# A change to a kernel

A Trainium2 kernel in raw Bass. Each change is traced through the code before it is run; then its result is given, and at the end why.

## The inputs

From the reference program:

~~~python
D_MODEL = 1024
BATCH = 1
SEQ = 512
DEPTH = 1
CHUNK = 64
D_MIX = D_MODEL
HEAD_DIM = 64
N_HEADS_A = 8
N_HEADS_B = 8
D_A = N_HEADS_A * HEAD_DIM
D_B = N_HEADS_B * HEAD_DIM
SG_BLOCK = 128
Q_BLOCK = 128
D_FF = 2816
CONV_W = 3
EPS = 1e-6
D_IN = 2 * D_A + 3 * D_B + N_HEADS_B
D_MIX_2 = D_MODEL
DN_WIDTH = D_MIX_2 // 2
DN_HEAD_K = 128
DN_HEAD_V = 128
DN_HEADS = DN_WIDTH // DN_HEAD_V
CONV_WIDTH = 4
DF_WIDTH = D_MIX_2 - DN_WIDTH
DF_HEAD_QK = 64
DF_HEAD_V = 2 * DF_HEAD_QK
DF_HEADS = DF_WIDTH // DF_HEAD_V
DN_QK = DN_HEADS * DN_HEAD_K
DN_V = DN_HEADS * DN_HEAD_V
DF_QK = DF_HEADS * 2 * DF_HEAD_QK
DF_V = DF_HEADS * DF_HEAD_V
COL_SIZES = (DN_QK, DN_QK, DN_V, DN_V, DN_HEADS, DN_HEADS, DF_QK, DF_QK, DF_V, DF_V)
IN_COLS = sum(COL_SIZES)
COL_OFFSETS = tuple(int(o) for o in np.cumsum(COL_SIZES)[:-1])
_drawn_inputs = setup_inputs
def setup_inputs(seed=0):
    out = dict(first_inputs(seed))
    for name, value in second_inputs(seed + 1).items():
        if name != "x":
            out[name + "_2"] = value
    return out
def setup_inputs(seed=0):
    import zlib
    import numpy as np
    out = dict(_drawn_inputs(seed))
    spreads = {}
    factors = {'norm_mix_g': 2.924,
     'sg_ln_g': 7.09,
     'norm_ffn_g': 4.031,
     'b_conv': 3.631,
     'dn_out_gain_2': 2.917,
     'q_gain_2': 7.882,
     'k_gain_2': 7.853,
     'lambda_q1_2': 6.177,
     'lambda_k1_2': 8.0,
     'df_out_gain_2': 3.71}
    for name, (base, spread) in spreads.items():
        noise = np.random.default_rng([zlib.crc32(name.encode()), seed]).standard_normal(out[name].shape)
        drawn = base * np.exp(spread * noise) if base else spread * noise
        out[name] = __import__('jax').numpy.asarray(drawn.astype(out[name].dtype))
    for name, factor in factors.items():
        out[name] = (out[name] * factor).astype(out[name].dtype)
    return out
~~~

## The kernel

This version passes the check below. Parts that the changes do not touch are left out, as marked.

~~~python
from contextlib import ExitStack
import numpy as np
import concourse.bass as bass
from concourse import mybir
F32 = mybir.dt.float32
F32R = mybir.dt.float32r
ALU = mybir.AluOpType
ACT = mybir.ActivationFunctionType
AX_X = mybir.AxisListType.X
P = 128
T = 512
D = 1024
KC = D // P
# ... lines 14 to 22 left out
U_VB = 0
# ... lines 24 to 36 left out
RING = 4
# ... lines 38 to 52 left out
C_GMIX, C_GFFN, C_GFIN, C_GN2 = (_cols(KC) for _ in range(4))
# ... lines 54 to 57 left out
C_FB, C_ALOG, C_DTB, C_DNG, C_QG, C_KG, C_DFG = (_cols(1) for _ in range(7))
C_LAM = _cols(4)
NPAR = _at
K_ID, K_ONE, K_HALF, K_CAUSAL, K_GNEG, K_LV = 0, 128, 256, 384, 896, 1024
# ... lines 62 to 73 left out
def _attention(heads, score="A", weigh="D", turn="B", attend="C", ahead=None):
    slots = []
    for n in range(NB * heads + 3):
        slot = []
        if 1 <= n <= NB * heads:
            slot.append((weigh, n - 1))
        if n < NB * heads:
            slot.append((score, n))
        if ahead and n % NB == 2 and n // NB + 1 < heads:
            slot.append((ahead, n // NB + 1))
        values = [(attend, (n - 6) // NB)] if n >= 6 and (n - 6) % NB == 0 else []
        turned = [(turn, n - 2)] if 2 <= n < NB * heads + 2 else []
        slots.append(slot + (values + turned if ahead else turned + values))
    return slots
def _flat(slots):
    return [x for slot in slots for x in slot]
# ... lines 90 to 138 left out
def _ring(order):
    out = []
    for what, n in order:
        if what == "kqv" and n:
            out.append(("ring", U_KQV + n + RING - 1))
        out.append((what, n))
        if what in ("qk", "u") and n[1] == 1:
            out.append(("ring", U_QK + MIX1_UNITS.index((what, n[0])) + RING - 1))
        elif what == "gate" and n == 2:
            out.append(("ring", U_WO + RING - 1))
        elif what == "wo" and n in (3, 5):
            out.append(("ring", U_WO + RING + n // 4))
        elif what == "ba":
            out.append(("ring", U_KQV + RING - 1))
        elif what == "dfv" and n % 2 == 1:
            out.append(("ring", U_DFV + n // 2 + RING - 1))
        elif what == "dfqk" and n[0] < 8 and n[1] == 1:
            out.append(("ring", U_DFQK + n[0] + RING - 1))
        elif what == "z" and n[1] == 1:
            out.append(("ring", U_Z + n[0] + RING - 1))
        elif what == "w2" and n == 0:
            out.append(("ring", U_WO2 + RING - 1))
# ... lines 161 to 175 left out
PALL = P * NB * (NB + 1) // 2
def build(nc, x_t, wstream, params, consts, sgw_t, sgb, out_t):
    with ExitStack() as ctx:
        here = [16512]
        def place(name, shape, dt, at=None):
            size = 4 * int(np.prod(shape[1:]))
            if at is None:
                at = here[0]
                here[0] += (size + 31) // 32 * 32
            return nc.alloc_sbuf_tensor_at(name, shape, dt, offset=at)
        def sem(name):
            return ctx.enter_context(nc.semaphore(name))
        X_AT = here[0]
        X = place("X", [P, KC, T], F32)
        GH = place("GH", [P, KC, T], F32R)
        GL = place("GL", [P, KC, T], F32R)
        RAW_AT = here[0]
        RAW = place("RAW", [P, RING, 1024], F32)
        LO = place("LO", [P, RING, 1024], F32R, RAW_AT)
# ... lines 195 to 201 stand in the diff
        KB = 1024
        MT = place("MT", [P, 8, T], F32, arena)
        KT1 = place("KT1", [P, 4, T], F32, arena + 16 * KB)
        VB = place("VB", [P, NB, 512], F32, arena + 24 * KB)
        P1 = place("P1", [P, 2, PALL], F32, arena + 32 * KB)
        PT1 = place("PT1", [P, NB, T], F32, arena + 42 * KB)
        NCB = place("NCB", [P, 2, T], F32, arena + 50 * KB)
        NCD = place("NCD", [P, 2, T], F32, arena + 54 * KB)
        FR = place("FR", [P, 3, T], F32, arena + 58 * KB)
        FRP = place("FRP", [P, 2, T], F32R, arena + 58 * KB)
        SGW = place("SGW", [P, 8, P], F32, arena + 64 * KB)
        SGB = place("SGB", [P, 4, P], F32, arena + 68 * KB)
        VA = place("VA", [P, NB, 512], F32, arena + 70 * KB)
        SQV = place("SQV", [P, NB, 512], F32, arena + 78 * KB)
        MH = place("MH", [P, KC, T], F32R, arena + 64 * KB)
        ML = place("ML", [P, KC, T], F32R, arena + 80 * KB)
        AH = place("AH", [P, NFF, T], F32R, arena)
        AL = place("AL", [P, NFF, T], F32R, arena + 44 * KB)
        AB = place("AB", [P, 2, T + 2], F32, arena + 88 * KB)
# ... lines 221 to 260 left out
        PS = [ctx.enter_context(nc.psum_tensor(f"bank{b}", [P, 512], F32)) for b in range(8)]
        EPSC = SM[:, 0:4]
# ... lines 263 to 268 left out
        S1 = SM[:, 62:64]
# ... lines 270 to 276 left out
        IDENT, ONES, HALF = (CON[:, c:c + P] for c in (K_ID, K_ONE, K_HALF))
        CAUSAL = CON[:, K_CAUSAL:K_CAUSAL + 512]
        GNEG = CON[:, K_GNEG:K_GNEG + P]
        def level_mask(l):
            return CON[:, K_LV + P * l:K_LV + P * (l + 1)]
        def par(c, n=1, p0=0, p1=P):
            return PAR[p0:p1, c:c + n]
        def heads(ap):
            return ap.rearrange("p (h c) -> p h c", h=4)
        x_landed = [sem(f"x_landed{k}") for k in range(KC)]
        par_landed, con_landed, masks_landed = sem("par_landed"), sem("con_landed"), sem("masks_landed")
        sg_landed = sem("sg_landed")
        w_landed = [sem(f"w_landed{s}") for s in range(RING)]
        hi_landed = [sem(f"hi_landed{s}") for s in range(RING)]
        unit_split, unit_done = sem("unit_split"), sem("unit_done")
        stored, x_spilled = sem("stored"), sem("x_spilled")
        sq_made, sq_added, ss_made = sem("sq_made"), sem("sq_added"), sem("ss_made")
        sqb_made, sqb_added, gg_made = sem("sqb_made"), sem("sqb_added"), sem("gg_made")
        r1_root, r1_made, r1_mm, ms_made = sem("r1_root"), sem("r1_made"), sem("r1_mm"), sem("ms_made")
        mh_made, ml_made = sem("mh_made"), sem("ml_made")
        fh_made, fl_made = sem("fh_made"), sem("fl_made")
        rms_made, rcol_made, rb_mm, rb_ready = sem("rms_made"), sem("rcol_made"), sem("rb_mm"), sem("rb_ready")
# ... lines 299 to 305 stand in the diff
        sgw_masked = sem("sgw_masked")
        idr_made, negc_high, negc_split = sem("idr_made"), sem("negc_high"), sem("negc_split")
        g_high, g_split = sem("g_high"), sem("g_split")
        f_made, f_log, negc_ready = sem("f_made"), sem("f_log"), sem("negc_ready")
        gelu_made = sem("gelu_made")
        ncb_mm, ncb_made = sem("ncb_mm"), sem("ncb_made")
        s_made, max_made, exp_made, p_ready = (sem(n) for n in ("s_made", "max_made", "exp_made", "p_ready"))
        pt_mm, pt_freed, pv_made, attended = (sem(n) for n in ("pt_mm", "pt_freed", "pv_made", "attended"))
        gate_mm, gated = sem("gate_mm"), sem("gated")
        conv_started, conv_made = sem("conv_started"), sem("conv_made")
        silu_ff, ff_made, ah_made, al_made = (sem(n) for n in ("silu_ff", "ff_made", "ah_made", "al_made"))
        down_done, wo_done = sem("down_done"), sem("wo_done")
        lam_prod, lam_mm, lam_exp, lam_made = (sem(n) for n in ("lam_prod", "lam_mm", "lam_exp", "lam_made"))
        ba_v, ba_a = sem("ba_v"), sem("ba_a")
        cv_a, cv_v, cv_s = sem("cv_a"), sem("cv_v"), sem("cv_s")
        cols_mm, cols_made, gcb_mm, gcb_made = (sem(n) for n in ("cols_mm", "cols_made", "gcb_mm", "gcb_made"))
        dfv_freed = sem("dfv_freed")
        l2_sq, l2_mm, l2_rt, l2_rc, l2_bc, l2_made = (
            sem(n) for n in ("l2_sq", "l2_mm", "l2_rt", "l2_rc", "l2_bc", "l2_made"))
# ... lines 325 to 330 left out
        u_mm, w_mm, uw_made = sem("u_mm"), sem("w_mm"), sem("uw_made")
        st_made, ws_mm, vn_made, ot_mm, kv_mm, od_made = (
            sem(n) for n in ("st_made", "ws_mm", "vn_made", "ot_mm", "kv_mm", "od_made"))
        ds_mm, dmax, dexp, dw_made = (sem(n) for n in ("ds_mm", "dmax", "dexp", "dw_made"))
        dpt_mm, dpt_freed, dpv_mm, dpv_freed = (sem(n) for n in ("dpt_mm", "dpt_freed", "dpv_mm", "dpv_freed"))
        silu_z = sem("silu_z")
        o_sq, o_mm, o_rt, o_rc, o_bc, o_made = (sem(n) for n in ("o_sq", "o_mm", "o_rt", "o_rc", "o_bc", "o_made"))
        def bank_of(g):
            return PS[g % 2]
        def up_bank(g):
            return PS[g % 4]
        def turn_of(what, n):
            return MIX1_UNITS.index((what, n))
        def out_bank(m):
            return PS[(G_WO2 % 2, 1 - G_WO2 % 2, 6, 7)[m % 4]]
        def out_tile(t):
            return (DQ, QT)[t // 4][:, t % 4, :]
        block = ctx.enter_context(nc.Block())
        @block.sync
# ... lines 350 to 362 stand in the diff
                    sp.dma_start(RAW[:, s, :],
                                 wstream[bass.ds(2 * i + s // 2, 1), :, 1024 * (s % 2):1024 * (s % 2 + 1)]
                                 .rearrange("o p n -> p (o n)")).then_inc(w_landed[s], 16)
            for m in range(KC):
                sp.wait_ge(gemm_freed, G_WO2 + m + 1)
                sp.dma_start(out_t[P * m:P * (m + 1), :], XR[:, m, :]).then_inc(stored, 16)
# ... lines 369 to 377 stand in the diff
                    pool.dma_start(HI[:, s, :],
                                   wstream[bass.ds(2 * i + s // 2, 1), :, 1024 * (s % 2):1024 * (s % 2 + 1)]
                                   .rearrange("o p n -> p (o n)")).then_inc(hi_landed[s], 16)
        @block.tensor
        def _(pe):
            def three(out, w, x, k, first, last, flip=False):
                (wh, wl), (xh, xl) = w, x
                for n, (a, b) in enumerate(((wh, xh), (wh, xl), (wl, xh))):
                    if flip:
                        a, b = b, a
                    mm = pe.matmul(out, a, b, start=(first and n == 0), stop=(last and n == 2))
                return mm
            def ring(u, blk, n=P):
                s = u % RING
                return HI[:, s, n * blk:n * (blk + 1)], LO[:, s, n * blk:n * (blk + 1)]
            def product(u, g, made, m0, high=GH, low=GL, ks=range(KC), out=None):
                pe.wait_ge(unit_split, u + 1)
                if g >= 2 and out is None:
                    pe.wait_ge(gemm_freed, g - 1)
                if out is None:
                    out = bank_of(g)
                for k in ks:
                    pe.wait_ge(made, m0 + k + 1)
                    mm = three(out[:, :], ring(u, k), (high[:, k, :], low[:, k, :]), k, k == 0, k == KC - 1)
                if k == KC - 1:
                    mm.then_inc(unit_done, 1)
            def product_out(m, ks):
                if m < 2:
                    pe.wait_ge(gemm_freed, G_WO2 + m - 1)
                elif m < 4:
                    pe.wait_ge(vn_made, 8)
                    pe.wait_ge(st_made, 9)
                else:
                    pe.wait_ge(gemm_freed, G_WO2 + m - 3)
                if ks[0] == 0:
                    product(U_WO2 + m, G_WO2 + m, fl_made, 0, FH, FL, range(4), out_bank(m))
                if ks[-1] == KC - 1:
                    product(U_WO2 + m, G_WO2 + m, gl_made, 3 * KC - 4, GH, GL, range(4, KC), out_bank(m))
# ... lines 416 to 422 stand in the diff
                            pe.wait_ge(*last_bank)
                        mm = three(PS[banks[b]][:, :], ring(u, k % 2, 512),
                                   (GH[:, k, P * b:P * (b + 1)], GL[:, k, P * b:P * (b + 1)]),
                                   k, k == 0, k == KC - 1, flip=True)
                    if k % 2 == 1:
                        mm.then_inc(unit_done, 1)
            def token_sums(out, src, groups=ONES[:, 0:1]):
                n = groups.shape[1]
                for b in range(NB):
                    mm = pe.matmul(out[:, n * b:n * (b + 1)], src[:, P * b:P * (b + 1)], groups, start=True, stop=True)
                return mm
            def over_rows(out, column):
                for b in range(NB):
                    mm = pe.matmul(out[:, P * b:P * (b + 1)], column(b), IDENT, start=True, stop=True)
                return mm
            def sum_squares(n):
                pe.wait_ge(sq_added, KC * (n + 1))
                token_sums(PS[7], ACC).then_inc(ss_made, 1)
# ... lines 441 to 448 stand in the diff
            spread_rms(0, PS[2])
            pe.wait_ge(va_freed, 2)
            product(U_F, G_F, gl_made, 0)
            def product_mixed(k):
                if k == 0:
                    pe.wait_ge(gated, 4)
                    pe.wait_ge(exp_made, 32)
                u = U_WO + k // 2
                pe.wait_ge(unit_split, u + 1)
                pe.wait_ge(ml_made, k + 1)
                for m in range(4):
                    mm = three(PS[m][:, :], ring(u, 4 * (k % 2) + m), (MH[:, k, :], ML[:, k, :]), k,
                               k == 0, k == KC - 1)
                    if k == KC - 1 and m < 3:
                        mm.then_inc(wo_done, 1)
                if k % 2 == 1:
                    mm.then_inc(unit_done, 1)
            def one_row(out, rows, h, parts):
                for n in range(2):
                    mm = pe.matmul(out[:, :], IDR[0:rows, h:h + 1].to_broadcast([rows, P]), parts[0:rows, n, :],
                                   start=(n == 0), stop=(n == 1))
                return mm
            def spread_decay(h):
                pe.wait_ge(negc_split, 1)
                if h >= 1:
                    pe.wait_ge(ncb_made, h)
                else:
                    pe.wait_ge(va_freed, 4)
                one_row(PS[7], 8, h, FRP).then_inc(ncb_mm, 1)
            def scores(n):
                h, i = n // NB, n % NB
# ... lines 480 to 487 left out
            def turn(n):
# ... lines 489 to 517 left out
            for what, n in MIX1_ORDER:
# ... lines 519 to 525 left out
                elif what == "B":
                    turn(n)
# ... lines 528 to 530 left out
                    gate(n)
                elif what == "wo":
                    product_mixed(n)
            pe.wait_ge(ncb_made, 8)
            pe.wait_ge(attended, 4)
            for m in range(4, KC):
                product(U_WO + m, G_WO + m, ml_made, 0, MH, ML, out=PS[m])
            def product_up(q, ks):
                pe.wait_ge(gemm_freed, G_WO + 4)
                product(U_UP + q, G_UP + q, gl_made, KC, ks=ks, out=up_bank(G_UP + q))
            product_up(0, range(KC - 1))
            product_up(1, range(2))
            sum_squares(1)
            product_up(1, range(2, KC - 1))
            spread_rms(1)
            product_up(0, (KC - 1,))
            product_up(1, (KC - 1,))
            for q in (2, 3):
                product_up(q, range(KC))
            with pe.Fori(1, NFF // 2) as i:
                for q in range(4):
                    u, g = U_UP + q, G_UP + q
                    pe.wait_ge(unit_split, 4 * i + (u + 1))
                    pe.wait_ge(gemm_freed, 4 * i + (g - 3))
                    for k in range(KC):
                        mm = three(up_bank(g)[:, :], ring(u, k), (GH[:, k, :], GL[:, k, :]), k, k == 0, k == KC - 1)
                    mm.then_inc(unit_done, 1)
            for m in range(KC):
                pe.wait_ge(gemm_freed, G_DN + m - (1 if m else 3))
                for c in range(NFF):
                    n = NFF * m + c
                    u = U_DN + n // 8
                    if n % 8 == 0:
                        pe.wait_ge(unit_split, u + 1)
                    if m == 0:
                        pe.wait_ge(al_made, c + 1)
                    mm = three(bank_of(G_DN + m)[:, :], ring(u, n % 8), (AH[:, c, :], AL[:, c, :]), c,
                               c == 0, c == NFF - 1)
                    if n % 8 == 7:
                        mm.then_inc(unit_done, 1)
                    elif c == NFF - 1:
                        mm.then_inc(down_done, 1)
            def lam():
                pe.wait_ge(lam_prod, 1)
                pe.matmul(PS[2][:, 0:2], ONES[0:64, :], LP[0:64, :], start=True, stop=True).then_inc(lam_mm, 1)
            def spread_row(h):
                one_row(PS[(2, 3, 7, 2)[h]], 4, h, RSP).then_inc(gcb_mm, 1)
            def rows_to_columns():
                pe.wait_ge(ba_a, 7)
                for b in range(NB):
                    mm = pe.transpose(PS[4][:, P * b:P * (b + 1)], RS[:, P * b:P * (b + 1)], IDENT)
                mm.then_inc(cols_mm, 1)
                pe.wait_ge(rb_ready, 3)
                pe.wait_ge(lam_exp, 1)
                pe.wait_ge(g_split, 1)
                for h in range(3):
# ... lines 587 to 602 left out
            def blk(b):
                return slice(P * b, P * (b + 1))
# ... lines 605 to 734 left out
            for what, n in MIX2_ORDER:
# ... lines 736 to 758 left out
                elif what == "dfv":
# ... lines 760 to 763 left out
                    product_tokens(U_DFV, (0, 1, 6, 7), 2 * KC, (n,))
# ... lines 765 to 794 left out
                elif what == "A":
                    df_scores(n)
                elif what == "B":
                    df_turn(n)
                elif what == "C":
                    df_attend(n)
                elif what == "z":
                    n, part = n
                    if n == 0:
                        pe.wait_ge(dexp, 32)
                    product(U_Z + n, G_Z + n, gl_made, 2 * KC, ks=range(2 * part, 2 * part + 2))
                elif what == "os":
                    out_sums(n)
                elif what == "og":
                    spread_out(n)
                elif what == "w2":
                    product_out(n, range(4))
            for m in range(KC):
                product_out(m, range(4 if m < 4 else 0, KC))
# ... lines 814 to 822 stand in the diff
                act.activation(SQ[:, 0, :], X[:, k, :], ACT.Square).then_inc(sq_made, 1)
            def root(n):
                act.wait_ge(ss_made, n + 1)
                act.activation(RCOL, PS[7][:, 0:NB], ACT.Sqrt, scale=1.0 / D, bias=EPSC[:, 0:1])\
                   .then_inc(rms_made, 1)
            def keep_rms(n, bank=PS[7]):
                act.wait_ge(rb_mm, n + 1)
                act.activation(RB[:, :], bank[:, :], ACT.Copy).then_inc(rb_ready, 1)
            def high(src, k, gain=None):
                act.activation(GH[:, k, :], src, ACT.Copy, scale=1.0 if gain is None else gain)\
                   .then_inc(gh_made, 1)
# ... lines 834 to 839 stand in the diff
            for e in range(2):
                act.dma_start(SGB[64 * e:64 * e + 64, :, :],
                              sgb[:, e, :].unsqueeze(0).to_broadcast([64, 4, P])).then_inc(sg_landed, 16)
            root(0)
            act.wait_ge(rcol_made, 1)
            act.wait_ge(unit_done, U_VB + 4)
            for b in range(NB):
                act.activation(VB[:, b, :], PS[2 + b][:, :], ACT.Copy, scale=RCOL[:, b:b + 1]).then_inc(vb_freed, 1)
            act.wait_ge(unit_done, U_VA + 4)
            for b, bank in enumerate((0, 1, 6, 7)):
                act.activation(VA[:, b, :], PS[bank][:, :], ACT.Gelu, scale=RCOL[:, b:b + 1]).then_inc(va_freed, 1)
                if b == 1:
                    keep_rms(0, PS[2])
            act.wait_ge(f_made, 1)
            act.activation(FR[0:8, 1, :], FR[0:8, 0, :], ACT.Abs).then_inc(f_log, 1)
            act.wait_ge(f_log, 1)
            act.activation(FR[0:8, 1, :], FR[0:8, 1, :], ACT.Exp, scale=-1.0).then_inc(f_log, 1)
            act.wait_ge(f_log, 2)
            act.activation(FR[0:8, 1, :], FR[0:8, 1, :], ACT.Ln, bias=EPSC[0:8, 3:4]).then_inc(f_log, 1)
            act.activation(IDR[:, :], IDENT[:, 0:8], ACT.Copy).then_inc(idr_made, 1)
            act.wait_ge(negc_ready, 1)
            act.activation(FRP[0:8, 0, :], FR[0:8, 2, :], ACT.Copy).then_inc(negc_high, 1)
            for what, h in MIX1_ORDER:
# ... lines 863 to 866 left out
                elif what == "ln" and n == (1, NB - 1):
                    act.wait_ge(ln_summed, NB)
                    act.activation(LNV, LNV, ACT.Sqrt, scale=1.0 / HD, bias=EPSC[:, 0:1]).then_inc(ln_root, 1)
                elif what == "K":
# ... lines 871 to 873 left out
                    act.activation(NCB[:, h % 2, :], PS[7][:, :], ACT.Copy).then_inc(ncb_made, 1)
# ... lines 875 to 883 left out
                elif what == "B":
# ... lines 885 to 888 left out
                    act.activation(PT1[:, 0:i + 1, P * i:P * (i + 1)],
                                   PS[4 + n % 2][:, 0:P * (i + 1)].rearrange("p (j c) -> p j c", c=P),
                                   ACT.Copy).then_inc(pt_freed, 1)
# ... lines 892 to 895 left out
                elif what == "split":
# ... lines 897 to 900 left out
                    act.activation(MH[:, h, :], MT[:, h, :], ACT.Copy).then_inc(mh_made, 1)
# ... lines 902 to 913 left out
            def high_value(t, tt):
                act.wait_ge(ff_made, t + 1)
                act.activation(AH[:, bass.ds(t, 1), :], PR[:, tt:tt + 1, :], ACT.Copy).then_inc(ah_made, 1)
# ... lines 917 to 939 left out
            act.activation(R1C, PS[7][:, 0:NB], ACT.Sqrt, scale=1.0 / D, bias=EPSC[:, 0:1]).then_inc(r1_root, 1)
            act.wait_ge(ms_made, 1)
            act.activation(RCOL, SS2C, ACT.Sqrt, scale=1.0 / D, bias=EPSC[:, 0:1]).then_inc(rms_made, 1)
            act.wait_ge(rb_mm, 3)
            act.activation(RB[:, :], PS[7][:, :], ACT.Copy).then_inc(rb_ready, 1)
            def rows(stage):
                if stage == 0:
# ... lines 947 to 952 left out
                    act.activation(R2[0:4, :], R2[0:4, :], ACT.Ln, bias=EPSC[0:4, 3:4]).then_inc(ba_a, 1)
                else:
# ... lines 955 to 959 left out
                    act.activation(RSP[0:4, 0, :], RS[0:4, :], ACT.Copy).then_inc(g_high, 1)
            def tile_of(t):
                return (KT, QT, VT)[t // 4][:, t % 4, :]
            for what, n in MIX2_ORDER:
# ... lines 964 to 968 left out
                elif what == "kqv":
                    act.wait_ge(gemm_freed, G_KQV + n + 1)
                    act.activation(tile_of(n), CB[:, n % 2, 3:T + 3], ACT.Copy,
# ... lines 972 to 979 left out
                elif what in ("cols", "cols3"):
                    for h in range(3) if what == "cols" else (3,):
                        act.wait_ge(gcb_mm, h + 1)
                        act.activation(EG[:, h, :], PS[(2, 3, 7, 2)[h]][:, :], ACT.Copy).then_inc(gcb_made, 1)
# ... lines 984 to 987 left out
                elif what == "dfv" and n == KC - 1:
                    act.wait_ge(rcol_made, 3)
                    act.wait_ge(unit_done, U_DFV + 4)
                    for b, bank in enumerate((0, 1, 6, 7)):
                        act.activation(DV[:, b, :], PS[bank][:, :], ACT.Copy, scale=RCOL[:, b:b + 1])\
                           .then_inc(dfv_freed, 1)
                elif what == "l2r":
                    act.wait_ge(l2_mm, 4 * n + 4)
                    act.activation(L2C[:, 4 * n:4 * n + 4, :],
                                   PS[5][:, 16 * n:16 * n + 16].rearrange("p (t b) -> p t b", b=NB), ACT.Sqrt,
                                   scale=1.0 if n == 0 else 128.0,
                                   bias=EPSC[:, 0:1] if n == 0 else EPSC[:, 1:2]).then_inc(l2_rt, 1)
                elif what == "dfqk":
# ... lines 1001 to 1011 left out
                    elif part == 2:
# ... lines 1013 to 1015 left out
                        act.activation(QNR[:, :], bank_of(G_DFQK + m)[:, :], ACT.Sqrt,
                                       scale=1.0 if m % 2 == 0 else 1.0 / HD,
                                       bias=EPSC[:, 2:3] if m % 2 == 0 else EPSC[:, 0:1]).then_inc(qn_rt, 1)
# ... lines 1019 to 1023 left out
                elif what == "X":
                    b, l = n
                    act.wait_ge(xt_mm, step(b, l) + 1)
                    act.activation(XT[:, b % 2, :, :], heads(PS[3 + 2 * (b % 2)][:, :]), ACT.Copy)\
                       .then_inc(xt_made, 1)
                elif what == "W":
                    act.wait_ge(u_mm, n + 1)
                    act.activation(VT[:, :, P * n:P * (n + 1)], heads(PS[2 + 2 * (n % 2)][:, :]), ACT.Copy)\
                       .then_inc(uw_made, 1)
                    act.wait_ge(w_mm, n + 1)
                    act.activation(KT[:, :, P * n:P * (n + 1)], heads(PS[3 + 2 * (n % 2)][:, :]), ACT.Copy)\
                       .then_inc(uw_made, 1)
                elif what == "sb" and n % 2 == 1:
                    act.wait_ge(ot_mm, n + 1)
                    act.activation(QT[:, :, CH * (n - 1):CH * (n + 1)], heads(PS[2][:, :]), ACT.Copy)\
# ... lines 1039 to 1051 left out
                elif what == "B":
# ... lines 1053 to 1056 left out
                    act.activation(PT2[:, 0:i + 1, P * i:P * (i + 1)],
                                   PS[6][:, 0:P * (i + 1)].rearrange("p (j c) -> p j c", c=P),
                                   ACT.Copy).then_inc(dpt_freed, 1)
                elif what == "C":
                    act.wait_ge(dpv_mm, n + 1)
                    act.activation(DQ[:, n, :], PS[7][:, :], ACT.Copy).then_inc(dpv_freed, 1)
# ... lines 1063 to 1075 left out
                elif what == "or":
                    tiles = slice(4 * n, 4 * n + 4)
                    act.wait_ge(o_mm, tiles.stop)
                    act.activation(OC[:, tiles, :], PS[5][:, NB * tiles.start:NB * tiles.stop]
                                   .rearrange("p (t b) -> p t b", b=NB), ACT.Sqrt,
                                   scale=1.0 / P, bias=EPSC[:, 0:1]).then_inc(o_rt, 1)
                elif what == "oh":
                    act.wait_ge(o_made, n + 1)
                    if n < 4:
                        act.wait_ge(dpv_mm, 4)
                        act.wait_ge(dw_made, 16)
                        act.activation(FH[:, n, :], out_tile(n), ACT.Copy).then_inc(fh_made, 1)
                    else:
                        act.wait_ge(unit_done, U_WO2)
                        high(out_tile(n), n)
                    act.dma_start(XR[:, n, :], out_t[P * n:P * (n + 1), :]).then_inc(x_landed[n], 16)
        @block.vector
        def _(dve):
            chain = [0]
            def then(ins):
                chain[0] += 1
                ins.then_inc(v_chain, 1)
                dve.wait_ge(v_chain, chain[0])
# ... lines 1099 to 1105 stand in the diff
                    dve.tensor_tensor(GL[:, k, :], src, GH[:, k, :].bitcast(F32), ALU.subtract).then_inc(gl_made, 1)
                else:
                    dve.scalar_tensor_tensor(GL[:, k, :], src, gain, GH[:, k, :].bitcast(F32),
                                             ALU.mult, ALU.subtract).then_inc(gl_made, 1)
            def add_square(n, k):
                dve.wait_ge(sq_made, KC * n + k + 1)
                if k == 0:
                    if n:
                        dve.wait_ge(ss_made, n)
                    dve.tensor_copy(ACC, SQ[:, 0, :]).then_inc(sq_added, 1)
                else:
                    dve.wait_ge(sq_added, KC * n + k)
                    dve.tensor_tensor(ACC, ACC, SQ[:, 0, :], ALU.add).then_inc(sq_added, 1)
            def invert_rms(n):
                dve.wait_ge(rms_made, n + 1)
                dve.reciprocal(RCOL, RCOL).then_inc(rcol_made, 1)
                dve.wait_ge(rb_ready, n + 1)
            def evacuate(g, unit, out, rows=P):
                dve.wait_ge(unit_done, unit + 1)
# ... lines 1125 to 1138 stand in the diff
            dve.wait_ge(rms_made, 1)
            dve.reciprocal(RCOL, RCOL).then_inc(rcol_made, 1)
            for u in range(U_F, U_F + 4):
                ring_low(u)
            dve.wait_ge(masks_landed, 16)
            dve.wait_ge(sg_landed, 48)
            dve.memset(SGW[64:128, :, 0:64], 0.0).then_inc(sgw_masked, 1)
            def over_group(col):
                return col.unsqueeze(2).to_broadcast([P, 8, HD])
            def layer_norm(stage, b):
                groups = VA[:, b, :].rearrange("p (h d) -> p h d", d=HD)
                mean, deviation = LNS[:, 8 * b:8 * b + 8], LNV[:, 8 * b:8 * b + 8]
                if stage == 0:
                    dve.wait_ge(va_freed, b + 1)
                    then(dve.tensor_reduce(mean, groups, AX_X, ALU.add))
                    then(dve.tensor_scalar(mean, mean, 1.0 / HD, None, ALU.mult))
                    dve.tensor_tensor(groups, groups, over_group(mean), ALU.subtract).then_inc(ln_centered, 1)
                elif stage == 1:
                    dve.wait_ge(ln_squared, b + 1)
# ... lines 1158 to 1174 left out
            dve.tensor_tensor(FRP[0:8, 1, :], FR[0:8, 2, :], FRP[0:8, 0, :].bitcast(F32), ALU.subtract)\
# ... lines 1176 to 1195 left out
            for what, n in MIX1_ORDER:
                if what == "ring":
                    ring_low(n)
                elif what in ("qk", "u") and n[1] == 3:
                    n = n[0]
                    unit, g = U_QK + turn_of(what, n), G_QK + turn_of(what, n)
                    if what == "qk" and n % 2 == 0:
                        dve.wait_ge(unit_done, unit + 1)
                        dve.scalar_tensor_tensor(MT[:, 4 + n // 2, :], bank_of(g)[:, :], HD ** -0.5, RB[:, :],
# ... lines 1205 to 1228 left out
                elif what == "split":
                    dve.wait_ge(mh_made, n + 1)
                    dve.tensor_tensor(ML[:, n, :], MT[:, n, :], MH[:, n, :].bitcast(F32), ALU.subtract)\
# ... lines 1232 to 1234 left out
                    dve.wait_ge(wo_done, m + 1)
                else:
                    dve.wait_ge(unit_done, U_WO + m + 1)
                dve.tensor_tensor(X[:, m, :], X[:, m, :], PS[m][:, :], ALU.add).then_inc(gemm_freed, 1)
            for m in range(4):
                add_mixed(m)
            for m in range(KC):
                if m >= 4:
                    add_mixed(m)
                dve.wait_ge(gemm_freed, G_WO + m + 1)
                low(X[:, m, :], m, 1, par(C_GFFN + m))
                add_square(1, m)
                if m in (0, 2):
                    ring_low(U_WO + 6 + m // 2)
                elif 4 <= m < 7:
                    ring_low(U_UP + m - 4)
            invert_rms(1)
            then(dve.memset(AB[:, :, 0:2], 0.0))
            c0 = chain[0]
# ... lines 1254 to 1261 stand in the diff
                t = 2 * i + tt
                dve.wait_ge(unit_done, 2 * t + (U_UP + gv + 1))
                dve.tensor_tensor(AB[:, gv, 2:T + 2], up_bank(G_UP + 2 * tt + gv)[:, :], RB[:, :], ALU.mult)\
                   .then_inc(gemm_freed, 1)
            def convolved(i, tt, gv):
                t = 2 * i + tt
                dve.wait_ge(gemm_freed, 2 * t + (G_UP + gv + 1))
                dve.wait_ge(conv_started, 2 * t + (gv + 1))
                dve.scalar_tensor_tensor(YC[:, gv, :], AB[:, gv, 1:T + 1],
                                         PAR[:, bass.ds(6 * t + (C_FCW + 3 * gv + 1), 1)], YC[:, gv, :],
                                         ALU.mult, ALU.add).then_inc(v_chain, 1)
                dve.wait_ge(v_chain, 2 * t + (c0 + gv + 1))
                dve.scalar_tensor_tensor(YC[:, gv, :], AB[:, gv, 0:T],
                                         PAR[:, bass.ds(6 * t + (C_FCW + 3 * gv), 1)], YC[:, gv, :],
                                         ALU.mult, ALU.add).then_inc(conv_made, 1)
            def gated_value(i, tt):
                t = 2 * i + tt
                dve.wait_ge(silu_ff, t + 1)
                dve.wait_ge(conv_made, 2 * t + 2)
                dve.tensor_tensor(PR[:, tt, :], YC[:, 0, :], YC[:, 1, :], ALU.mult).then_inc(ff_made, 1)
            def low_value(t, tt):
                dve.wait_ge(ff_made, t + 1)
                dve.wait_ge(ah_made, t + 1)
                dve.tensor_tensor(AL[:, bass.ds(t, 1), :], PR[:, tt:tt + 1, :], AH[:, bass.ds(t, 1), :].bitcast(F32),
                                  ALU.subtract).then_inc(al_made, 1)
# ... lines 1287 to 1302 left out
            ring_low(U_DN + RING - 1)
            ring_low(U_DN + RING)
# ... lines 1305 to 1307 left out
            for m in range(KC):
                for u in range(U_DN + NFF * m // 8, U_DN + NFF * (m + 1) // 8):
                    if U_DN < u < U_BA - 1:
                        ring_low(u + RING)
# ... lines 1312 to 1325 left out
            ring_low(U_BA - 1 + RING)
# ... lines 1327 to 1335 left out
            def rows(stage):
# ... lines 1337 to 1339 left out
                else:
# ... lines 1341 to 1351 left out
                    dve.tensor_tensor(R1[0:4, :].rearrange("p (c n) -> p c n", n=CH),
                                      rows_by_chunk[:, :, CH - 1:CH].to_broadcast([4, T // CH, CH]),
                                      rows_by_chunk, ALU.subtract).then_inc(ba_v, 1)
# ... lines 1355 to 1358 left out
            def block_decays(b):
                dve.wait_ge(gcb_made, 4)
                dve.wait_ge(cols_made, 1)
                then(dve.tensor_tensor(AQK[:, b, :, :], EG[:, :, P * b:P * (b + 1)], over_head(COLS[:, b, 0, :]),
                                       ALU.subtract))
# ... lines 1364 to 1372 left out
            def block_inputs(b):
                s = b % 2
                A, B = (heads(PS[n + 2 * s][:, :]) for n in (2, 3))
                cols = slice(P * b, P * (b + 1))
# ... lines 1377 to 1383 left out
            def masked_y(b, l):
# ... lines 1385 to 1390 left out
                if l == 0:
                    dve.wait_ge(ym_made, step(b, l) + 1)
                    dve.tensor_tensor(XI[:, b % 2, :, :], IDENT.unsqueeze(1).to_broadcast([P, 4, P]),
                                      YM[:, b % 2, :, :], ALU.subtract).then_inc(xi_made, 1)
            def next_inverse(b, l):
                dve.wait_ge(z_mm, (b // 2) * 2 * (LEVELS - 1) + 2 * (l - 1) + b % 2 + 1)
                dve.wait_ge(xi_made, step(b, l - 1) + 1)
                dve.tensor_tensor(XI[:, b % 2, :, :], XI[:, b % 2, :, :], heads(PS[3 + 2 * (b % 2)][:, :]),
                                  ALU.subtract).then_inc(xi_made, 1)
# ... lines 1400 to 1410 left out
            def difference(n):
# ... lines 1412 to 1418 left out
                then(dve.tensor_scalar(S1[:, 0:1], rc[:, 1:2], NEGLAM, None, ALU.mult))
                dve.scalar_tensor_tensor(p, PB[:, 0:w], S1[:, 0:1], p, ALU.mult, ALU.add).then_inc(dw_made, 1)
            for what, n in MIX2_ORDER:
                if what == "ring":
                    ring_low(n)
                elif what == "scalars":
                    dve.wait_ge(g_high, 1)
                    dve.tensor_tensor(RSP[0:4, 1, :], RS[0:4, :], RSP[0:4, 0, :].bitcast(F32), ALU.subtract)\
                       .then_inc(g_split, 1)
                    dve.wait_ge(lam_exp, 1)
                    dve.scalar_tensor_tensor(NEGLAM, LE[:, 1:2], -LAMBDA_INIT, LE[:, 0:1],
                                             ALU.add, ALU.subtract).then_inc(lam_made, 1)
# ... lines 1431 to 1468 left out
                elif what == "dfqk":
                    n, part = n
                    if n >= 1 and part >= 2:
                        half = slice(256 * (part - 2), 256 * (part - 1))
                        dve.wait_ge(qn_rt, n)
                        dve.reciprocal(QNR[:, half], QNR[:, half]).then_inc(qn_rc, 1)
# ... lines 1475 to 1488 left out
                elif what == "sa":
# ... lines 1490 to 1493 left out
                    dve.tensor_tensor(new, new, heads(PS[6][r:r + 64, :]), ALU.subtract).then_inc(vn_made, 1)
# ... lines 1495 to 1513 left out
                elif what == "or":
                    tiles = slice(4 * n, 4 * n + 4)
# ... lines 1516 to 1525 left out
                elif what == "ol":
                    dve.wait_ge(o_made, n + 1)
                    if n < 4:
                        dve.wait_ge(fh_made, n + 1)
                        dve.tensor_tensor(FL[:, n, :], out_tile(n), FH[:, n, :].bitcast(F32), ALU.subtract)\
                           .then_inc(fl_made, 1)
                    else:
                        dve.wait_ge(gh_made, 3 * KC + n - 3)
                        dve.tensor_tensor(GL[:, n, :], out_tile(n), GH[:, n, :].bitcast(F32), ALU.subtract)\
                           .then_inc(gl_made, 1)
            for m in range(KC):
# ... lines 1537 to 1539 left out
                if m < KC - RING:
                    ring_low(U_WO2 + RING + m)
def _constants():
# ... lines 1543 to 1547 left out
    con[:, K_CAUSAL + 384:K_CAUSAL + 512] = np.where(i[None, :] <= i[:, None], 0.0, NEG)
# ... lines 1549 to 1559 left out
def _padded(parts):
    out = np.zeros((D, P), np.float32)
    for at, w in parts:
        out[:, at:at + w.shape[1]] = w
# ... lines 1564 to 1584 left out
def _parameters(i):
    p = np.zeros((P, NPAR), np.float32)
    def columns(at, v):
        v = v.reshape(-1, P).T
        p[:, at:at + v.shape[1]] = v
# ... lines 1590 to 1609 left out
def kernel(**inputs):
# ... lines 1611 to 1613 left out
    arrays = {
        "x_t": np.ascontiguousarray(i["x"][0].T),
        "wstream": _stream(i),
        "params": _parameters(i),
        "consts": _constants(),
# ... lines 1619 to 1627 left out
~~~

## The check

Each version is built for the chip and then run in the instruction-level simulator with its race detector on. The run must end, and the outputs must be finite and agree with the reference within bounds. A version can fail by a data race, a semaphore race, a deadlock, NaN or inf, wrong values, a read of memory that it has not written, or a refusal by the build. The simulator fills memory that was never written with NaN and refuses most reads of bytes that still belong to an earlier tile.

## Change 1, to the kernel above

~~~diff
--- before.py
+++ after.py
@@ -195,7 +195,9 @@
         HI = place("HI", [P, RING, 1024], F32R)
         CON = place("CON", [P, NCON], F32)
         PAR = place("PAR", [P, NPAR], F32)
+        RB_AT = here[0]
         RB = place("RB", [P, T], F32)
+        ZERO = place("ZERO", [P, T], F32R, RB_AT)
         SM = place("SM", [P, 320], F32)
         IDR = place("IDR", [P, 8], F32R)
         arena = here[0]
@@ -299,7 +301,8 @@
         gh_made, gl_made, x_updated = sem("gh_made"), sem("gl_made"), sem("x_updated")
         gemm_freed = sem("gemm_freed")
         v_chain = sem("v_chain")
-        eps_made = sem("eps_made")
+        eps_made, zero_made = sem("eps_made"), sem("zero_made")
+        first_high, first_half = sem("first_high"), sem("first_half")
         vb_freed, va_freed = sem("vb_freed"), sem("va_freed")
         ln_centered, ln_squared, ln_summed, ln_root, vn_ready = (
             sem(n) for n in ("ln_centered", "ln_squared", "ln_summed", "ln_root", "vn_ready"))
@@ -350,13 +353,17 @@
         def _(sp):
             def load_x(k):
                 sp.dma_start(X[:, k, :], x_t[P * k:P * (k + 1), :]).then_inc(x_landed[k], 16)
+            def load_half(u, half):
+                at = 1024 * (u % 2) + 512 * half
+                sp.dma_start(RAW[:, u, 512 * half:512 * (half + 1)], wstream[u // 2, :, at:at + 512])\
+                  .then_inc(w_landed[u], 16)
             load_x(0)
-            for u in range(RING):
-                sp.dma_start(RAW[:, u, :], wstream[u // 2, :, 1024 * (u % 2):1024 * (u % 2 + 1)])\
-                  .then_inc(w_landed[u], 16)
-                load_x(2 * u + 1)
-                if u < 3:
-                    load_x(2 * u + 2)
+            for k in range(KC):
+                load_half(k // 2, k % 2)
+                if k + 1 < KC:
+                    load_x(k + 1)
+                if k == 3:
+                    sp.dma_start(CON[:, 0:K_CAUSAL], consts[:, 0:K_CAUSAL]).then_inc(con_landed, 16)
             with sp.Fori(1, UNITS // 4) as i:
                 for s in range(RING):
                     sp.wait_ge(unit_done, 4 * i + (s - RING + 1))
@@ -369,9 +376,7 @@
             sp.wait_ge(stored, 16 * KC)
         @block.gpsimd
         def _(pool):
-            for u in range(RING):
-                pool.dma_start(HI[:, u, :], wstream[u // 2, :, 1024 * (u % 2):1024 * (u % 2 + 1)])\
-                    .then_inc(hi_landed[u], 16)
+            pool.memset(RB[:, :], 0.0).then_inc(zero_made, 1)
             with pool.Fori(1, UNITS // 4) as i:
                 for s in range(RING):
                     pool.wait_ge(unit_done, 4 * i + (s - RING + 1))
@@ -416,7 +421,10 @@
             def product_tokens(u0, banks, m0, kks=range(KC), last_bank=None):
                 for k in kks:
                     u = u0 + k // 2
-                    pe.wait_ge(unit_split, u + 1)
+                    if u < RING:
+                        pe.wait_ge(first_half, k + 1)
+                    else:
+                        pe.wait_ge(unit_split, u + 1)
                     pe.wait_ge(gl_made, m0 + k + 1)
                     for b in range(NB):
                         if last_bank and k == 0 and b == NB - 1:
@@ -441,8 +449,11 @@
             def spread_rms(n, bank=PS[7]):
                 pe.wait_ge(rcol_made, n + 1)
                 over_rows(bank, lambda b: RCOL[:, b:b + 1].to_broadcast([P, P])).then_inc(rb_mm, 1)
+            pe.wait_ge(zero_made, 1)
+            for _ in range(12):
+                pe.matmul(PS[6][:, :], ZERO[:, 0:P], ZERO[:, :], start=True, stop=True)
+            product_tokens(U_VB, (2, 3, 4, 5), 0)
             pe.wait_ge(con_landed, 16)
-            product_tokens(U_VB, (2, 3, 4, 5), 0)
             sum_squares(0)
             product_tokens(U_VA, (0, 1, 6, 7), 0, last_bank=(rms_made, 1))
             pe.wait_ge(vb_freed, 1)
@@ -814,9 +825,9 @@
         @block.scalar
         def _(act):
             act.dma_start(PAR[:, :], params).then_inc(par_landed, 16)
-            act.dma_start(CON[:, 0:K_CAUSAL], consts[:, 0:K_CAUSAL]).then_inc(con_landed, 16)
+            act.wait_ge(eps_made, 4)
+            act.activation(S1, EPSC[:, 0:2], ACT.Copy)
             act.wait_ge(par_landed, 16)
-            act.wait_ge(eps_made, 4)
             def square_tile(n, k):
                 if KC * n + k >= 1:
                     act.wait_ge(sq_added, KC * n + k)
@@ -834,6 +845,9 @@
             for k in range(KC):
                 act.wait_ge(x_landed[k], 16)
                 high(X[:, k, :], k, par(C_GMIX + k))
+                half = slice(512 * (k % 2), 512 * (k % 2 + 1))
+                act.wait_ge(w_landed[k // 2], 16 * (k % 2 + 1))
+                act.activation(HI[:, k // 2, half], RAW[:, k // 2, half], ACT.Copy).then_inc(first_high, 1)
                 square_tile(0, k)
             act.dma_start(CON[:, K_CAUSAL:NCON], consts[:, K_CAUSAL:NCON]).then_inc(masks_landed, 16)
             act.dma_start(SGW[:, :, :], sgw_t).then_inc(sg_landed, 16)
@@ -1099,7 +1113,6 @@
             for c, v in enumerate((EPS, 128 * EPS, 64 * EPS, 1.0)):
                 dve.memset(EPSC[:, c:c + 1], v).then_inc(eps_made, 1)
             dve.wait_ge(par_landed, 16)
-            dve.wait_ge(con_landed, 16)
             def low(src, k, n, gain=None):
                 dve.wait_ge(gh_made, KC * n + k + 1)
                 if gain is None:
@@ -1125,14 +1138,17 @@
                 dve.tensor_tensor(out, bank_of(g)[0:rows, :], RB[0:rows, :], ALU.mult).then_inc(gemm_freed, 1)
                 dve.wait_ge(gemm_freed, g + 1)
             def ring_low(u):
-                dve.wait_ge(hi_landed[u % RING], 16 * (u // RING + 1))
-                dve.wait_ge(w_landed[u % RING], 16 * (u // RING + 1))
+                dve.wait_ge(hi_landed[u % RING], 16 * (u // RING))
+                dve.wait_ge(w_landed[u % RING], 16 * (u // RING + 2))
                 dve.tensor_tensor(LO[:, u % RING, :], RAW[:, u % RING, :], HI[:, u % RING, :].bitcast(F32),
                                   ALU.subtract).then_inc(unit_split, 1)
             for k in range(KC):
                 low(X[:, k, :], k, 0, par(C_GMIX + k))
-                if k % 2 == 0:
-                    ring_low(k // 2)
+                half = slice(512 * (k % 2), 512 * (k % 2 + 1))
+                dve.wait_ge(first_high, k + 1)
+                rest = dve.tensor_tensor(LO[:, k // 2, half], RAW[:, k // 2, half], HI[:, k // 2, half].bitcast(F32),
+                                         ALU.subtract)
+                rest.then_inc(first_half, 1)
                 add_square(0, k)
             for u in range(U_VA, U_VA + 4):
                 ring_low(u)
@@ -1254,8 +1270,8 @@
             def low_next(i, tt, gv):
                 slot = (U_UP + 2 * tt + gv + RING - 1) % RING
                 turn = (U_UP + 2 * tt + gv + RING - 1) // RING
-                dve.wait_ge(hi_landed[slot], 16 * i + 16 * (turn + 1))
-                dve.wait_ge(w_landed[slot], 16 * i + 16 * (turn + 1))
+                dve.wait_ge(hi_landed[slot], 16 * i + 16 * turn)
+                dve.wait_ge(w_landed[slot], 16 * i + 16 * (turn + 2))
                 dve.tensor_tensor(LO[:, slot, :], RAW[:, slot, :], HI[:, slot, :].bitcast(F32),
                                   ALU.subtract).then_inc(unit_split, 1)
             def scaled(i, tt, gv):
~~~

### Trace

1. The hunks, in order.
 - Placement: ZERO, an F32R view of [P, T], is laid on RB's bytes.
 - Semaphores: `zero_made`, `first_high` and `first_half` are new.
 - SP: the first four ring units load as halves of 512 columns, two DMAs per unit on `w_landed[u]`, interleaved with X. The CON load moves to SP after k = 3.
 - Pool: the four first HI DMAs go; a memset of RB comes in.
 - PE `product_tokens`: units below RING wait on `first_half` instead of `unit_split`.
 - PE start: 12 matmuls of ZERO into PS[6]; the `con_landed` wait moves below the VB product.
 - ACT: the CON DMA goes, a Copy into S1 comes in, and the `eps_made` wait moves up.
 - ACT loop: HI halves are made from RAW by Copy, incrementing `first_high`.
 - DVE: the `con_landed` wait goes. `ring_low` and `low_next` have shifted counts for `hi_landed` and `w_landed`. The first LO halves are written inline, incrementing `first_half`.

2. ZERO on RB. Pool writes `RB[:, :]` and increments `zero_made`; PE waits for 1 before its 12 reads. The first later writer of RB is `keep_rms(0, PS[2])`, after `act.wait_ge(rb_mm, n + 1)`. That increment sits on a PE matmul issued after the twelve, and the Trainium skill states that matmuls start and complete in program order. The reads are therefore finished before ACT overwrites RB. Sizes: the moving operand is 128 x 512, the stationary one 128 x 128, and the output fills one fp32 bank. PS[6] is next written by PE in the VA product with `k == 0` as start, so the zeros are discarded.

3. S1 Copy on ACT. It reads `EPSC[:, 0:2]` after `eps_made` reaches 4, which DVE's four memsets produce before DVE waits on anything printed. Two columns go to two columns in SM. The next printed writer of S1 is in `difference`, far along the DVE queue and behind many ACT products; lines omitted from `difference` decide nothing needed here.

4. CON. Do the removed waits leave a reader unguarded? `sum_squares(0)` and its ONES come after PE's moved `con_landed` wait. `spread_rms` and IDENT come later on PE. The ACT reader `IDR` from IDENT follows `root(0)`, which waits on `ss_made`, itself incremented after PE's CON wait. DVE reaches its mask uses after `rms_made`, a product of the same chain, plus `masks_landed`. The VB product reads only HI, LO, GH and GL. Ordered.

5. First halves, bytes. At k = 0 ACT waits `w_landed[0] >= 16`, writes HI[:, 0, 0:512] and sets `first_high` to 1. DVE waits for 1, reads RAW[:, 0, 0:512] and writes LO over the same bytes elementwise, setting `first_half` to 1. ACT's read of that RAW half is complete by then. At k = 1 the wait is 32 and the columns are 512:1024, disjoint from the first half. At k = 7, unit 3: wait 32, `first_high` 8, `first_half` 8. PE's block k covers n = 512 columns at `k % 2`, which is exactly that half. The bytes and names agree.

6. Can the wait for 16 be met wrongly? For even k, `w_landed[k // 2] >= 16` is reached while both halves of the unit may be in flight on one semaphore, with only `load_x` issued between them. The Trainium skill warns that two DMAs in flight on one semaphore can fill the count together, since up to 16 engines post separately. That is a real hazard on some schedules: mixed increments from the two halves could total 16. It remains a possible fault. If each DMA's increments arrive as a block and in issue order, the wait means what it says.

7. Shifted counts. `w_landed[s]` holds 32 after the first unit, 48 after unit 4 and 64 after unit 8. `ring_low(4)` waits 16 * (1 + 2) = 48, and `ring_low(8)` waits 64. `hi_landed` no longer gets the first 16, so unit 4 gives 16 and unit 8 gives 32, matching `16 * (u // RING)`. `low_next` takes the same shift: one turn fewer on `hi_landed` and one more on `w_landed`. These counts are consistent.

8. `unit_split`. Formerly `ring_low(k // 2)` ran four times in DVE's first loop, each ending `.then_inc(unit_split, 1)`, so units 0 to 3 left the count at 4. The new inline subtraction ends with `rest.then_inc(first_half, 1)` and then goes on to `add_square(0, k)`. Does anything else add those four? The first loop and the two `ring_low` loops after it are printed in full, and none does. ACT's HI halves increment `first_high` only. After the first loop `unit_split` is 0.

9. Were the waiters shifted by four? `product_tokens` keeps `pe.wait_ge(unit_split, u + 1)` for u at or above RING; `product` and the Fori loop keep `u + 1`. VB uses 8 k at two per unit, units 0 to 3, so VA starts at unit 4, the next unit both PE and DVE take from the ring. PE at U_VA, k = 0, needs `unit_split >= 5`.

10. Running it by hand. VB finishes on `first_half` 1 to 8 and `unit_done` reaches 4. SP and Pool load units 4 to 7 when `unit_done` reaches 1 to 4 (`4 * i + (s - RING + 1)`, i = 1). DVE runs `ring_low` for 4, 5, 6 and 7, so `unit_split` is 4. PE passes `sum_squares(0)`, then waits for 5 at unit 4 and stops.

 DVE proceeds: `rms_made` comes from `root(0)`, the reciprocal runs, then `ring_low(8)` (the U_F loop) waits `hi_landed[0] >= 32` and `w_landed[0] >= 64`. Those need unit 8, which SP and Pool issue at i = 2, s = 0 after `unit_done >= 5`. The fifth `unit_done` is the end of unit 4 on PE. PE waits for DVE, DVE for the DMAs, and both DMA issuers for PE.

11. Could an omitted line break the cycle? PE has only printed lines up to this point, and DVE's ring work up to `ring_low(8)` is printed. ACT sits at `unit_done >= U_VA + 4`. No engine has another path to the missing four increments.

12. Weighing. The shared `w_landed` wait in step 6 comes earlier in time. The missing `unit_split` increments stop the run on every schedule at the first VA unit. The forecast is that the run hangs, with a smaller chance that the shared semaphore is reported first.

Verdict before the run: it deadlocks (chance of passing: 2 in 100).

### Result

The version read memory that it had not written, or went out of bounds.

~~~text
RuntimeError: Attempt to read data for sbuf tensor ZERO_58 (id: 15) accessed memory that's potentially conflicting with
  - RB_57 (line 185, 
~~~

## Trying a fix

The message says that a read of ZERO_58 met bytes that may belong to RB_57; its tail is cut. Line 185 is the allocation in `place`. ZERO shares RB's offset, but `pool.memset(RB[:, :], 0.0)` writes only RB, while the 12 matmuls read ZERO. Step 2 checks the order and misses the owner; the memset through RB set the fault off. A repair must write those bytes through ZERO: an ACT Copy does so in F32R, as for IDR. Two more faults need mending. Steps 8 to 10 lack four `unit_split` increments, which the odd halves now supply. In step 6 two DMAs in flight share `w_landed`, so both halves now wait for the full 32; separate semaphores would cost four more.

~~~diff
--- before.py
+++ after.py
@@ -422,6 +422,6 @@
                 for k in kks:
                     u = u0 + k // 2
-                    if u < RING:
-                        pe.wait_ge(first_half, k + 1)
+                    if u < RING and k % 2 == 0:
+                        pe.wait_ge(first_half, k // 2 + 1)
                     else:
                         pe.wait_ge(unit_split, u + 1)
@@ -450,5 +450,5 @@
                 pe.wait_ge(rcol_made, n + 1)
                 over_rows(bank, lambda b: RCOL[:, b:b + 1].to_broadcast([P, P])).then_inc(rb_mm, 1)
-            pe.wait_ge(zero_made, 1)
+            pe.wait_ge(zero_made, 2)
             for _ in range(12):
                 pe.matmul(PS[6][:, :], ZERO[:, 0:P], ZERO[:, :], start=True, stop=True)
@@ -828,4 +828,6 @@
             act.wait_ge(eps_made, 4)
             act.activation(S1, EPSC[:, 0:2], ACT.Copy)
+            act.wait_ge(zero_made, 1)
+            act.activation(ZERO[:, :], RB[:, :], ACT.Copy).then_inc(zero_made, 1)
             act.wait_ge(par_landed, 16)
             def square_tile(n, k):
@@ -847,5 +849,5 @@
                 high(X[:, k, :], k, par(C_GMIX + k))
                 half = slice(512 * (k % 2), 512 * (k % 2 + 1))
-                act.wait_ge(w_landed[k // 2], 16 * (k % 2 + 1))
+                act.wait_ge(w_landed[k // 2], 32)
                 act.activation(HI[:, k // 2, half], RAW[:, k // 2, half], ACT.Copy).then_inc(first_high, 1)
                 square_tile(0, k)
@@ -1149,5 +1151,5 @@
                 rest = dve.tensor_tensor(LO[:, k // 2, half], RAW[:, k // 2, half], HI[:, k // 2, half].bitcast(F32),
                                          ALU.subtract)
-                rest.then_inc(first_half, 1)
+                rest.then_inc(unit_split if k % 2 else first_half, 1)
                 add_square(0, k)
             for u in range(U_VA, U_VA + 4):
~~~

ACT writes ZERO before PE passes count 2, so the matmuls read bytes that ZERO owns. Even halves bring `first_half` to 4 and odd halves bring `unit_split` to 4, as PE's waits need. The wait for 32 counts every increment of the first unit, and the next one follows `unit_done`. No semaphore is added. The risks are the in-place Copy between two views and a left-out line that uses a shifted count; a pass is likely. Chance of passing: 82 in 100.

The patched version passed the check.

The run confirms the whole patch, not each hunk alone; the patched version was not run on a chip. It cures the hang and the shared count. For ZERO it puts the same zeros under the right name. The cause says a repair "must write those bytes through ZERO", but bytes of its own for ZERO, if space allows and they too are written through ZERO, would also do. The wait for 32 gives up starting ACT's work on a unit's first half before its second half lands.

## Why change 1 failed

The deciding rule comes from the message and the check's statement: bytes belong to the name that last wrote them, and most reads under another name are refused, this one among them. Before the change these bytes had the one name RB.

By the code a chip would read the same zeros, ordered by `zero_made`, so only the checker objects to this read.

Two further rules rest on the code, since no run showed either fault alone. A waiter that asks for `u + 1` needs every earlier unit counted; before the change four calls of `ring_low` did that. A wait for 16 is safe only if each increment it does not count is ordered after the wait, or after the increments it counted. Two DMAs in flight on one `w_landed` have neither order, since nothing is ordered across DMA engines. Before the change each unit was one DMA, and the next on its semaphore followed `unit_done`.

The trace in hindsight. Step 2 went wrong. It set "Pool writes `RB[:, :]`" beside the reads of ZERO, then tested only order, shape and the later overwrite. LO on RAW's bytes shows the safe form: it is written as LO before PE reads it as LO.

Step 12 weighed only the hang and the step 6 hazard, but ZERO's reads open the PE queue, ahead of every product, so they come before the hang; the run met them before the step 6 hazard too.

The hang of steps 8 to 10 follows from the code but was not run by itself. The patched version lacks it: the odd halves give `unit_split` 4 increments, unit 4 adds the fifth, and PE waits for 5. Step 6 was right to see a hazard, but its closing allowance for increments that arrive as a block rests on an order that the engines do not give.

To carry over. When a change lays a second tensor name on the bytes of another, check that the last write of the bytes before each read was made under the name that the read uses; a semaphore between a write under the other name and the read does not satisfy this checker.
